# A change to a kernel

A Trainium2 kernel in Tile for eight cores. Each change is traced through the code before it is run; then its result is given, and at the end why.

## The inputs

From the reference program:

~~~python
D_MODEL = 2048
BATCH = 1
SEQ = 256
DEPTH = 1
CHUNK = 64
D_HGRN = D_MODEL // 2
HGRN_HEAD_DIM = 128
HGRN_HEADS = D_HGRN // HGRN_HEAD_DIM
D_POOL = D_MODEL - D_HGRN
POOL_WINDOWS = (2, 4, 8, 16)
N_POOL_GROUPS = len(POOL_WINDOWS)
POOL_GROUP_DIM = D_POOL // N_POOL_GROUPS
D_IN = 4 * D_HGRN + D_POOL
D_FF = 5632
RMS_EPS = 1e-6
kernel_name = "hymba_style_hgrn2_pool_macaron_block"
_drawn_inputs = setup_float32
def setup_float32(seed: int = 0) -> dict:
    key = jax.random.key(0)
    ks = jax.random.split(key, 20)
    n = jax.random.normal
    def gain(k, d):
        return 1.0 + 0.02 * n(k, (DEPTH, d), jnp.float32)
    return {
        "x": n(ks[0], (BATCH, SEQ, D_MODEL), jnp.float32),
        "ffn1_pre_g": gain(ks[1], D_MODEL),
        "ffn1_w_gate": n(ks[2], (DEPTH, D_MODEL, D_FF), jnp.float32) * D_MODEL ** -0.5,
        "ffn1_w_up": n(ks[3], (DEPTH, D_MODEL, D_FF), jnp.float32) * D_MODEL ** -0.5,
        "ffn1_w_down": n(ks[4], (DEPTH, D_FF, D_MODEL), jnp.float32) * D_FF ** -0.5,
        "ffn1_post_g": gain(ks[5], D_MODEL),
        "mix_pre_g": gain(ks[6], D_MODEL),
        "w_in": n(ks[7], (DEPTH, D_MODEL, D_IN), jnp.float32) * D_MODEL ** -0.5,
        "hgrn_lb_logits": n(ks[8], (DEPTH + 1, D_HGRN), jnp.float32),
        "hgrn_g_norm": gain(ks[9], HGRN_HEAD_DIM),
        "w_pool": n(ks[10], (DEPTH, N_POOL_GROUPS, POOL_GROUP_DIM, POOL_GROUP_DIM), jnp.float32) * POOL_GROUP_DIM ** -0.5,
        "pool_scale": gain(ks[11], D_POOL),
        "w_out": n(ks[12], (DEPTH, D_MODEL, D_MODEL), jnp.float32) * D_MODEL ** -0.5,
        "mix_post_g": gain(ks[13], D_MODEL),
        "ffn2_pre_g": gain(ks[14], D_MODEL),
        "ffn2_w_gate": n(ks[15], (DEPTH, D_MODEL, D_FF), jnp.float32) * D_MODEL ** -0.5,
        "ffn2_w_up": n(ks[16], (DEPTH, D_MODEL, D_FF), jnp.float32) * D_MODEL ** -0.5,
        "ffn2_w_down": n(ks[17], (DEPTH, D_FF, D_MODEL), jnp.float32) * D_FF ** -0.5,
        "ffn2_post_g": gain(ks[18], D_MODEL),
    }
def setup_float32(seed=0):
    import zlib
    import numpy as np
    out = dict(_drawn_inputs(seed))
    spreads = {}
    factors = {'ffn1_pre_g': 3.28,
     'ffn1_post_g': 4.731,
     'hgrn_g_norm': 24.148,
     'pool_scale': 18.369,
     'mix_post_g': 10.977,
     'ffn2_pre_g': 18.521,
     'ffn2_post_g': 35.168}
    for name, (base, spread) in spreads.items():
        noise = np.random.default_rng([zlib.crc32(name.encode()), seed]).standard_normal(out[name].shape)
        drawn = base * np.exp(spread * noise) if base else spread * noise
        out[name] = __import__('jax').numpy.asarray(drawn.astype(out[name].dtype))
    for name, factor in factors.items():
        out[name] = (out[name] * factor).astype(out[name].dtype)
    return out
def setup_inputs():
    return {k: jnp.asarray(v).astype(jnp.bfloat16) for k, v in setup_float32(0).items()}
~~~

## The kernel

This version passes the check below. Parts that the changes do not touch are left out, as marked.

~~~python
import numpy as np
import ml_dtypes
from contextlib import ExitStack
import concourse.tile as tile
import concourse.bass as bass
from concourse import mybir
BF = mybir.dt.bfloat16
F32 = mybir.dt.float32
ALU = mybir.AluOpType
ACT = mybir.ActivationFunctionType
ENG = mybir.EngineType
GROUPS = [list(range(8))]
# ... lines 13 to 36 left out
    for lv in range(7):
# ... lines 38 to 55 left out
class Sched:
    def __init__(self):
        self.free = dict(T=0.0, V=0.0, A=0.0, G=0.0, N=0.0)
        self.now = 0.0
# ... lines 60 to 63 left out
    def spawn(self, gen, prio, at=0.0):
        self.n += 1
        th = [gen, prio, self.n, None, at]
        self.step(th, None)
# ... lines 68 to 81 left out
    def set(self, key, t):
        self.flags[key] = t
        for th in self.parked.pop(key, ()):
            th[3], th[4] = "N", max(self.now, t)
            self.q.append(th)
# ... lines 87 to 98 left out
def kernel(tc, ins, outs):
# ... lines 100 to 105 left out
    V, A, G, T, D = nc.vector, nc.scalar, nc.gpsimd, nc.tensor, nc.sync
    with ExitStack() as es:
        wp = es.enter_context(tc.tile_pool(name="w", bufs=1))
        sp = es.enter_context(tc.tile_pool(name="s", bufs=1))
        tp = es.enter_context(tc.tile_pool(name="t", bufs=2))
# ... lines 111 to 113 left out
        def bank(shape, dt=F32):
            return pp.tile(shape, dt, name="bank", tag="bank")
        gu = wp.tile([128, 16, 1408], BF, name="gu")
        wd = wp.tile([128, 6, 2048], BF, name="wd")
        win = wp.tile([128, 16, 768], BF, name="win")
        wo = wp.tile([128, 2, 2048], BF, name="wo")
        xb = [xp.tile([128, 2048], BF, name=f"xb{h}") for h in range(2)]
        cst = sp.tile([128, C_N], BF, name="cst")
        ident = cst[:, 0:128]
        gp16 = sp.tile([16, 128], BF, name="gp16")
# ... lines 124 to 133 left out
        def load(o, i, depth=None):
            ins_ = D.dma_start(out=o, in_=i)
            if depth and len(paced) >= depth:
                tc.add_manual_dep(
                    ins_.ins,
                    paced[-depth].ins.name,
# ... lines 140 to 143 left out
        def load_gu(n, k0, k1, depth=None):
            for k in range(k0, k1):
                for j, w in enumerate(("gate", "up")):
                    src = ins[f"ffn{n}_w_{w}"][0].rearrange("(k p) f -> p k f", p=128)
                    load(gu[:, k, j * 704 : (j + 1) * 704], src[:, k], depth)
        wd2 = win[:].rearrange("p k f -> p (k f)").rearrange("p (r f) -> p r f", r=8)
        def load_wd2(depth=None):
            src = ins["ffn2_w_down"][0].rearrange("(r q) f -> r q f", r=8)
            for c in range(3):
                p = 96 if c == 2 else 128
                sc = src[:, 256 * c : 256 * c + 2 * p].rearrange("r (p k) f -> p r (k f)", k=2)
                for r in range(0, 8, 2):
                    load(wd2[0:p, r : r + 2, c * 512 : (c + 1) * 512], sc[:, r : r + 2], depth)
        wv = ins["w_in"][0].rearrange("(k p) c -> p k c", p=128)
        def load_win(depth, i):
            o, n, c0 = ((0, 128, pid * 128 + 1024), (128, 128, pid * 128), (256, 128, pid * 128 + 2048), (384, 128, pid * 128 + 3072), (512, 256, grp * 256 + 4096))[i]
            for k in range(0, 16, 4):
                load(win[:, k : k + 4, o : o + n], wv[:, k : k + 4, bass.ds(c0, n)], depth)
        def load_wo(depth):
# ... lines 163 to 170 stand in the diff
        load(xb[1][:], ins["x"][0, 128:256])
        load_gu(1, 4, 9)
        pid = D.partition_id()
        grp = nc.s_assert_within(pid >> 1, 0, 3)
        load_gu(1, 9, 10)
        load(ones[:], ones_d[:, :])
        load_gu(1, 10, 11)
        for h in range(2):
            xv = ins["x"][0][bass.ds(pid * 16 + h * 128, 16), :].rearrange("t (b c) -> b t c", b=8)
            load(xsb[:, h], xv)
            load_gu(1, 11 + h, 12 + h)
        for i, nm in enumerate(("ffn1_post_g", "mix_pre_g", "mix_post_g", "ffn2_pre_g")):
            load(g5[:, i], ins[nm][0].rearrange("(b c) -> b c", b=8))
# ... lines 184 to 186 left out
        wd1 = ins["ffn1_w_down"][0]
        for k in range(6):
            p = 128 if k < 5 else 64
            load(wd[0:p, k], wd1[k * 128 : k * 128 + p], 4)
            if k == 1:
                load(lbl[:], ins["hgrn_lb_logits"][:, :])
                load(psc[:], ins["pool_scale"][:, :])
            if k == 3:
                load(gnb[:], ins["hgrn_g_norm"][:].partition_broadcast(128))
        load_win(4, 0)
        load_win(4, 1)
        load_win(4, 2)
        load_win(4, 3)
        load(cst[:, 256:], cst_d[:, 256:])
        load_win(4, 4)
        load(gp2[:], ins["ffn2_post_g"][0][bass.ds(pid * 256, 256)].partition_broadcast(128))
# ... lines 203 to 227 stand in the diff
        xres = [xsb[:, 0], xsb[:, 1]]
        xg = [None, None]
        gx = [None, None]
        mix = {}
        S = Sched()
        LAT = 0.2
        def op(eng, ready, dur, fn):
            now = yield (eng, ready)
            fn()
            S.free[eng] = now + dur
            return now + dur + LAT
        def mm(n):
            return n / 1950.0
        def v1(n):
            return 0.075 + n * 1.04e-3
        def v2(n):
            return 0.075 + n * 0.52e-3
        def ac(n):
            return 0.09 + n * 0.83e-3
        def gp(n):
            return 0.12 + n * 2.0e-3
        def either(ready, n, fv, fa):
            if max(S.free["A"], ready) <= max(S.free["V"], ready):
                t = yield from op("A", ready, ac(n), fa)
            else:
                t = yield from op("V", ready, v1(n), fv)
            return t
        def copy_any(ready, n, o, i):
            t = yield from either(ready, n, lambda: V.tensor_copy(o, i), lambda: A.copy(o, i))
            return t
        def rms_pow(ready, ms_ap, scale, eps, r, n=1):
            v = tp.tile([128, n], F32, name=f"rv{n}")
            t = yield from op(
                "V", ready, v1(n), lambda: V.tensor_scalar(out=v[:], in0=ms_ap, scalar1=scale, scalar2=eps, op0=ALU.mult, op1=ALU.add)
            )
            m = mhalf[:] if n == 1 else mhalf[:].to_broadcast([128, n])
            t = yield from op("G", t, 0.45 + 2e-3 * n, lambda: G.tensor_tensor(out=r, in0=v[:], in1=m, op=ALU.pow))
            return t
        def x_prep(h, ready):
            for q in range(4):
                yield from x_quad(h, q, ready[q // 2])
        def x_quad(h, q, ready):
            box = {}
            def f():
                box["ps"] = bank([128, 4, 128], BF)
                for j in range(4):
                    kt = q * 4 + j
                    T.transpose(box["ps"][:, j], xb[h][:, kt * 128 : (kt + 1) * 128], ident)
            t = yield from op("T", ready, 4 * mm(128), f)
            def fv():
                V.tensor_tensor(
                    out=xT1[h][:, q * 4 : q * 4 + 4],
                    in0=box["ps"][:],
                    in1=gT[:, q * 4 : q * 4 + 4].unsqueeze(2).to_broadcast([128, 4, 128]),
                    op=ALU.mult,
                )
            def fa():
                for j in range(4):
                    kt = q * 4 + j
# ... lines 287 to 292 stand in the diff
                t = yield from op("A", t, 4 * ac(128), fa)
            S.set(("xT", h, q), t)
        def x_stats(h, ready):
            junk = tp.tile([128, 2048], BF, name="ysb")
            ss = sp.tile([128, 1], F32, name=f"ss0{h}")
            t = yield from op("A", ready, ac(2048), lambda: A.activation(junk[:], xb[h][:], ACT.Square, accum_out=ss[:]))
            r = sp.tile([128, 1], F32, name=f"r0{h}")
            t = yield from rms_pow(t, ss[:], 1.0 / 2048, EPS, r[:])
            S.set(("r", 0, h), t)
            mix["r", 0, h] = r[:]
        CW = (256, 256, 192)
        def ffn(st, h, lhs, k_major):
            banks = [None] * 3
            def gmm(k, c):
                if banks[c] is None:
                    banks[c] = bank([128, 512])
                w = CW[c]
                T.matmul(
                    banks[c][:, 0 : 2 * w].rearrange("p (a b) -> p a b", a=2),
                    lhsT=lhs(k),
                    rhs=gu[:, k].rearrange("p (a b) -> p a b", a=2)[:, :, c * 256 : c * 256 + w],
# ... lines 314 to 325 left out
            seen = set()
# ... lines 327 to 373 left out
        def final(h, b, t):
# ... lines 375 to 377 left out
            tv = yield from op("V", t, v1(256), lambda: V.tensor_tensor(out=yg[:], in0=b[:], in1=gp2[:], op=ALU.mult))
            ta = yield from op("A", t, ac(256) + 0.1, lambda: A.activation(junk[:], b[:], ACT.Square, accum_out=ss[:]))
            incs = []
            def f1():
                incs.append(cc.remote_dma_broadcast_einops(ag[h][:], yg[:], remote_sem=semof["y", h], repeat="R p f -> S p R f"))
            def f2():
                incs.append(cc.remote_dma_broadcast_einops(sst[h][:], ss[:], remote_sem=semof["y", h], repeat="R p f -> S p R f"))
                cc.wait_inc(semof["y", h], sum(incs), acquire=[ag[h][:], sst[h][:]])
            yield from op("G", tv, 0.3, f1)
            t = yield from op("G", ta, 0.3, f2)
            t = t + 2.3
            s1 = sp.tile([128, 1], F32, name=f"s1{h}")
            rr = sp.tile([128, 1], F32, name=f"rr{h}")
            t = yield from op(
                "V", t, 0.1, lambda: V.tensor_reduce(out=s1[:], in_=sst[h][:, :, 0], axis=mybir.AxisListType.X, op=ALU.add)
            )
            if h == 1:
                rt = sp.tile([128, 1], F32, name="rt")
                t = yield from op("A", t, 0.1, lambda: A.activation(rt[:], s1[:], ACT.Sqrt, scale=4.0 / 2048, bias=eps4[:]))
                t = yield from op("V", t, 0.08, lambda: V.reciprocal(rr[:], rt[:]))
            else:
                t = yield from rms_pow(t, s1[:], 4.0 / 2048, 4.0 * EPS, rr[:])
            yf = ag[h][:].rearrange("p r c -> p (r c)")
            xf = x2f[h][:].rearrange("p r c -> p (r c)")
            xo = tp.tile([128, 2048], BF, name="ysb")
            ys = tp.tile([128, 2048], BF, name="ysb") if h else None
            rows = slice(h * 128, (h + 1) * 128)
            def stt(e, lo, hi):
                e.scalar_tensor_tensor(out=xo[:, lo:hi], in0=yf[:, lo:hi], scalar=rr[:], in1=xf[:, lo:hi], op0=ALU.mult, op1=ALU.add)
            def put(lo, hi):
                D.dma_start(out=out[0, rows, lo:hi], in_=xo[:, lo:hi])
            if h == 0:
                for lo in range(0, 2048, 512):
                    yield from op("V", t, v1(512), lambda: stt(V, lo, lo + 512))
# ... lines 412 to 426 stand in the diff
            else:
                t = yield from copy_any(t, 512, y[:, c * 512 : (c + 1) * 512], b[:])
            S.set(("y", st, h, c), t)
        def h_chunk(st, h, c, b, hT, t):
            w, o = CW[c], c * 256
            sg = tp.tile([128, 256], BF, name="sg")
            yield ("flag", ("r", st, h))
            r = mix["r", st, h]
            t = yield from op("A", max(t, S.now), ac(w), lambda: A.activation(sg[:, 0:w], b[:, 0:w], ACT.Silu, scale=r))
            t = yield from op(
                "V",
                t,
                v1(w) + 0.06,
                lambda: V.scalar_tensor_tensor(
                    out=hh[h][:, o : o + w], in0=b[:, w : 2 * w], scalar=r, in1=sg[:, 0:w], op0=ALU.mult, op1=ALU.mult
# ... lines 442 to 445 left out
            def f():
                box["ps"] = bank([128, 2, 128], BF)
                for j in range(2):
                    cols = hh[h][:, o + j : o + w : 2] if st == 2 else hh[h][:, o + j * 128 : o + (j + 1) * 128]
                    T.transpose(box["ps"][0:p, j], cols, ident)
            t = yield from op("T", t, 2 * mm(128), f)
            if st == 2:
                hs = sp.tile([128, 2, 128], BF, name=f"hs{h}{c}")
                t = yield from copy_any(t, 256, hs[0:p], box["ps"][0:p])
                def fsend():
                    sem = semof[f"h{c}", h]
                    dst = hag[h][c][0:p]
                    inc = cc.remote_dma_broadcast_einops(
                        dst, hs[0:p].rearrange("p a b -> p (a b)"), remote_sem=sem, repeat="R p f -> S p R f"
                    )
                    cc.wait_inc(sem, inc, acquire=[dst])
                t = yield from op("G", t, 0.3, fsend)
                t += 2.6
                if c == 2:
                    yield from op("G", t - 2.6, 0.3, mix["x2", h])
            else:
                t = yield from copy_any(t, 256, hT[:, c * 2 : c * 2 + 2], box["ps"][:])
            S.set(("hT", st, h, c), t)
            if (st, h, c) == (2, 1, 2):
                dz = sp.tile([128, 1], F32, name="dz")
                yield from op("A", S.now + 2.0, 1.3, lambda: A.activation(dz[:], eps4[:], ACT.Sqrt))
        def c_send(st, h, y):
            total = 0
            for c in range(4):
                yield ("flag", ("y", st, h, c))
# ... lines 476 to 478 left out
                piece = a2a[h][b0 * 16 : (c + 1) * 32]
                src = y[:, b0 * 256 : (c + 1) * 512].rearrange("p (b c) -> p b c", c=256)
                def f():
                    return cc.remote_dma_broadcast_einops(
                        piece, src, remote_sem=semof["a", st, h], rearrange="R (S p) b c -> S (b p) R c"
                    )
                incs = []
# ... lines 486 to 492 stand in the diff
                cc.wait_inc(semof["g", st, h], inc, acquire=[o])
            t = yield from op("G", t, 0.1, f)
            return t + 2.6
        def chain(st, h, t):
            a, half = a2a[h], st != 1
            box = {}
            def fs():
                box["s"] = bank([128, 256])
                for i in range(8):
                    T.matmul(box["s"][:], lhsT=ident, rhs=a[:, i], start=i == 0, stop=i == 7)
# ... lines 503 to 506 left out
            t = yield from op("A", t3, ac(256) + 0.1, lambda: A.activation(junk[:], s3[:], ACT.Square, accum_out=s4[:, 0:1]))
            yield ("flag", "setup1")
            S.spawn(chain_side(st, h, s3, t3, box, s4), h - 6)
            def f():
                box["b"] = bank([128, 1])
                T.matmul(box["b"][:], lhsT=ones[:], rhs=s4[:, 0:1], start=True, stop=True)
# ... lines 513 to 516 left out
            x1 = sp.tile([128, 256], BF if st else F32, name=f"x{st}_{h}")
            def fx():
                V.scalar_tensor_tensor(out=x1[:], in0=box["yg"][:], scalar=r[:], in1=xres[h], op0=ALU.mult, op1=ALU.add)
                xres[h] = x1[:]
            if st == 0:
                yield ("flag", ("side", st, h))
            w = sp.tile([128, 3], F32, name=f"w{h}")
            def fw():
                m = box["mp"]
                V.tensor_scalar(out=w[:, 0:1], in0=m[:, 1:2], scalar1=r[:], scalar2=m[:, 0:1], op0=ALU.mult, op1=ALU.add)
                V.tensor_scalar(out=w[:, 1:2], in0=w[:, 0:1], scalar1=r[:], scalar2=m[:, 2:3], op0=ALU.mult, op1=ALU.add)
# ... lines 528 to 530 left out
            def fr1():
                t = yield from op("V", max(tr, S.now), 0.33, fw)
                t = yield from op(
                    "V",
                    t - LAT,
                    0.07,
                    lambda: V.tensor_scalar(out=v[:], in0=w[:, 1:2], scalar1=0.0, scalar2=EPS, op0=ALU.max, op1=ALU.add),
                )
                tg = yield from op("G", t, 0.5, lambda: G.tensor_tensor(out=r1[:], in0=v[:], in1=mhalf[:], op=ALU.pow))
                return t, tg, r1
            if st == 0:
                t, tg, _ = yield from fr1()
            xn = tp.tile([128, 256], BF, name="xn")
            xp_ = tp.tile([128, 256], F32, name="xpre") if st == 0 else xn
            yield ("flag", ("xg", st, h))
            yield ("flag", ("yg2", st, h))
            t = yield from op(
                "V",
                max((t if st == 0 else tr) - LAT, S.now),
                v1(256),
                lambda: V.scalar_tensor_tensor(out=xp_[:], in0=box["yg2"][:], scalar=r[:], in1=xg[h][:], op0=ALU.mult, op1=ALU.add),
            )
            if st == 0:
                t = yield from op(
                    "V", tg, 0.2, lambda: V.tensor_scalar(out=xn[:], in0=xp_[:], scalar1=r1[:], scalar2=None, op0=ALU.mult)
                )
            else:
                S.spawn(chain_r1(st, h, fr1), h - 5)
            def ft():
                box["ps"] = bank([128, 2, 128], BF)
                for ct in range(2):
                    T.transpose(box["ps"][:, ct], xn[:, ct * 128 : (ct + 1) * 128], ident)
            t = yield from op("T", t, 2 * mm(128), ft)
            m = tp.tile([128, 16, 2, 8], BF, name="m")
            t = yield from op(
                "V",
                t,
                0.2,
# ... lines 569 to 574 stand in the diff
            if st == 0:
                yield from make_xg(1, h, x1[:], t)
            else:
                def fs2():
                    inc = cc.remote_dma_broadcast_einops(
                        x2f[h][:], x1[:], remote_sem=semof["x", h], repeat="R (b t) c -> S (R t) b c", sizes=dict(b=8)
                    )
                    cc.wait_inc(semof["x", h], inc, acquire=[x2f[h][:]])
                mix["x2", h] = fs2
        def chain_r1(st, h, fr1):
            yield ("flag", ("side", st, h))
            _, t, r1 = yield from fr1()
            def f():
                inc = cc.remote_dma_broadcast_einops(
# ... lines 589 to 595 stand in the diff
            box["yg"] = yg = tp.tile([128, 256], F32, name="yg")
            t = yield from op("V", t, v1(256), lambda: V.tensor_tensor(out=yg[:], in0=s3[:], in1=gall[:, 2 * st], op=ALU.mult))
            junk = tp.tile([128, 256], BF, name="jk")
            junk2 = tp.tile([128, 256], BF, name="jk2")
            box["yg2"] = yg2 = tp.tile([128, 256], F32, name="yg2")
            S.spawn(chain_yg2(st, h, yg, yg2, t), h - 6)
            ta = yield from op("A", t, ac(256) + 0.1, lambda: A.activation(junk[:], yg[:], ACT.Square, accum_out=s4[:, 2:3]))
            yield ("flag", ("xg", st, h))
            tv = yield from op(
                "V",
                t - LAT,
                v1(256) + 0.1,
                lambda: V.scalar_tensor_tensor(
                    out=junk2[:], in0=s3[:], scalar=2.0, in1=gx[h][:], op0=ALU.mult, op1=ALU.mult, accum_out=s4[:, 1:2]
                ),
            )
            yield ("flag", ("xg", st, h))
            def f():
                box["mp"] = bank([128, 3])
                T.matmul(box["mp"][:], lhsT=ones[:], rhs=s4[:, 1:4], start=True, stop=True)
            tm = yield from op("T", max(ta, tv), 0.1, f)
            S.set(("side", st, h), tm)
        def chain_yg2(st, h, yg, yg2, t):
            t = yield from op("G", t, gp(256), lambda: G.tensor_tensor(out=yg2[:], in0=yg[:], in1=gall[:, 2 * st + 1], op=ALU.mult))
            S.set(("yg2", st, h), t)
        def make_xg(st, h, x, t):
            w = sp.tile([128, 256], F32, name=f"xg{h}")
            junk = tp.tile([128, 256], BF, name="jk3")
            yield from op(
                "A", t, ac(256) + 0.1, lambda: A.activation(junk[:], x, ACT.Square, accum_out=stt4[h][:, st % 2, 3:4])
            )
            t = yield from op("G", t, gp(256), lambda: G.tensor_tensor(out=w[:], in0=x, in1=gall[:, 2 * st + 1], op=ALU.mult))
            xg[h] = w
            w2 = sp.tile([128, 256], F32, name=f"gx{h}")
            t = yield from op("G", t, gp(256), lambda: G.tensor_tensor(out=w2[:], in0=x, in1=gall[:, 2 * st], op=ALU.mult))
            gx[h] = w2
            S.set(("xg", st, h), t)
        def lhs_ag(h):
            def f(k):
                b, ct = k // 2, k % 2
                return ag[h][:].rearrange("p r (t j) -> p (r t) j", j=16)[:, :, ct * 8 + b]
            return f
        def setup0():
            V.memset(warm[:], 0.0)
            A.activation(hh[0][:, 0:8], warm[:, 0:8], ACT.Silu)
            V.memset(mhalf[:], -0.5)
            V.memset(eps4[:], 4.0 * EPS)
            wb = bank([128, 512])
            for _ in range(5):
                T.matmul(wb[:], lhsT=warm[:, 0:128], rhs=warm[:], start=True, stop=True)
# ... lines 646 to 656 stand in the diff
                def f():
                    box["b"] = bank([128, (i1 - i0) * 256])
                    T.matmul(
                        box["b"][:], lhsT=cst[0:8, C_SEL : C_SEL + 128], rhs=g5[:, i0:i1].rearrange("p a b -> p (a b)"), start=True, stop=True
                    )
                t1 = yield from op("T", t, mm(512), f)
                yield from copy_any(t1, 512, gall[:, i0:i1].rearrange("p a b -> p (a b)"), box["b"][:])
            t1 = S.now
            for h in range(2):
                S.spawn(make_xg(0, h, xsb[:, h], t1), 3)
            S.set("setup1", S.now + 1)
        def setup2(t):
            box = {}
            def f():
                box["l"] = bank([128, 2], BF)
                T.transpose(box["l"][:], lbl[:], ident[0:2, 0:2])
                box["p"] = bank([128, 1])
                T.matmul(box["p"][:], lhsT=psc[:], rhs=cst[0:1, C_SEL : C_SEL + 1], start=True, stop=True)
# ... lines 675 to 677 left out
            B = sp.tile([128, 1], F32, name="Bc")
            Ac = sp.tile([128, 1], F32, name="Ac")
            nB = sp.tile([128, 1], F32, name="nB")
# ... lines 681 to 686 left out
            t = yield from op("A", t, 0.2, lambda: A.activation(d[:], d[:], ACT.Tanh, scale=0.5))
            def f2():
                V.tensor_scalar(out=B[:], in0=d[:], scalar1=-0.25, scalar2=0.25, op0=ALU.mult, op1=ALU.add)
                V.tensor_scalar(out=Ac[:], in0=d[:], scalar1=0.25, scalar2=0.75, op0=ALU.mult, op1=ALU.add)
                V.tensor_scalar(out=nB[:], in0=d[:], scalar1=0.25, scalar2=-0.25, op0=ALU.mult, op1=ALU.add)
            t = yield from op("V", t, 0.4, f2)
            mix.update(A=Ac, B=B, nB=nB, psc=pscT)
            S.set("setup2", t)
        def filler(n):
            fb = bank([128, 512])
            for _ in range(n):
                T.matmul(fb[:], lhsT=warm[:, 0:128], rhs=warm[:], start=True, stop=True)
        def mt(shape, dt, name):
            return mix["pool"].tile(shape, dt, name=name)
        def proj(h, o, n, token_major, t):
            lhs = lhs_ag(h)
            box = {}
            def f(k):
                if k == 0:
                    box["b"] = bank([128, n])
                w = win[:, k, o : o + n]
                if token_major:
                    T.matmul(box["b"][:], lhsT=lhs(k), rhs=w, start=k == 0, stop=k == 15)
                else:
                    T.matmul(box["b"][:], lhsT=w, rhs=lhs(k), start=k == 0, stop=k == 15)
            for k in range(0, 16, 2):
                t2 = yield from op("T", max(t, arr["win", o]), 2 * mm(n), lambda: (f(k), f(k + 1)))
            return box["b"], t2
# ... lines 715 to 771 stand in the diff
            yield ("flag", ("v", h))
            def f2():
                box["c"] = bank([128, 128])
                T.matmul(box["c"][:], lhsT=klt[:], rhs=mix["v", h][:], start=True, stop=True)
            t = yield from op("T", t, mm(128), f2)
            stt = sp.tile([128, 128], BF, name="state")
            t = yield from op("A", t, ac(128), lambda: A.copy(stt[:], box["c"][:]))
            mix["state"] = stt
            S.set("state", t)
        def m_v(h, b, t):
            v = mt([128, 128], BF, "v")
            t1 = yield from op("A", t, ac(128), lambda: A.copy(v[:], b[:]))
            mix["v", h] = v
            S.set(("v", h), t1)
        def m_g(h, b, t):
            gs = mt([128, 128], F32, "gs")
            t1 = yield from op("A", t, ac(128), lambda: A.activation(gs[:], b[:], ACT.Silu))
            t1 = yield from op("G", max(t1, arr["gnb"]), gp(128), lambda: G.tensor_tensor(out=gs[:], in0=gs[:], in1=gnb[:], op=ALU.mult))
            mix["gs", h] = gs
            S.set(("gs", h), t1)
        def m_u(h, t):
            ub, t1 = yield from proj(h, 512, 256, True, t)
            S.spawn(m_pool(h, ub, t1), h - 2)
        def m_pool(h, b, t):
            u = sp.tile([128, 256], BF, name=f"u{h}")
            t = yield from op("A", t, ac(256), lambda: A.copy(u[:], b[:]))
            mix["u", h] = u
            S.set(("u", h), t)
            if h == 1:
                yield ("flag", ("u", 0))
            box = {}
            def f1():
                box["p"] = bank([128, 2, 128])
                for c in range(2):
                    T.matmul(box["p"][:, c], lhsT=u[:, c * 128 : (c + 1) * 128], rhs=ptm[:, h], start=True, stop=h == 0)
                    if h == 1:
                        T.matmul(box["p"][:, c], lhsT=mix["u", 0][:, c * 128 : (c + 1) * 128], rhs=ptm[:, 2], start=False, stop=True)
            t = yield from op("T", t, (2 + 2 * h) * mm(128), f1)
            pl = mt([128, 2, 128], BF, "pl")
            t = yield from op("A", t, ac(256), lambda: A.copy(pl[:], box["p"][:]))
            def f2():
                box["y"] = bank([128, 128])
                for c in range(2):
                    T.matmul(box["y"][:], lhsT=wpl[:, c], rhs=pl[:, c], start=c == 0, stop=c == 1)
            t = yield from op("T", t, 2 * mm(128), f2)
            oT = mix["oT", h]
            t = yield from op("A", t, ac(128), lambda: A.activation(oT[:, 1], box["y"][:], ACT.Copy, scale=mix["psc"][:]))
            S.set(("pool", h), t)
        def mixer(h):
# ... lines 821 to 829 stand in the diff
            mix["qb", h] = qb
            S.set(("qb", h), t1)
            vb, t1 = yield from proj(h, 256, 128, True, t)
            S.spawn(m_v(h, vb, t1), h - 2)
# ... lines 834 to 841 stand in the diff
                box = {}
                def f():
                    box["g"] = bank([128, 4, 128])
# ... lines 845 to 851 stand in the diff
                tt[j] = yield from op(
                    "V",
                    t1,
                    v1(512),
                    lambda: V.tensor_tensor(
# ... lines 857 to 859 left out
                        op=ALU.mult,
                    ),
                )
            yield ("flag", ("v", h))
            if h == 1:
                yield ("flag", "state")
            v = mix["v", h]
            def fo(j):
# ... lines 868 to 874 stand in the diff
                t = yield from op("T", tt[j], 5 * mm(128), lambda: fo(j))
            ob = box["o"]
            junk = mt([128, 128], BF, "jo")
            sso = mt([128, 1], F32, "sso")
            t = yield from op("A", t, ac(128) + 0.1, lambda: A.activation(junk[:], ob[:], ACT.Square, accum_out=sso[:]))
            ro = sp.tile([128, 1], F32, name=f"ro{h}")
            t = yield from rms_pow(t, sso[:], 1.0 / 128, EPS, ro[:])
            yr = mt([128, 128], BF, "yr")
            yield ("flag", ("gs", h))
            t = yield from op(
                "V",
                t,
                v1(128),
                lambda: V.scalar_tensor_tensor(out=yr[:], in0=ob[:], scalar=ro[:], in1=mix["gs", h][:], op0=ALU.mult, op1=ALU.mult),
            )
            def ft():
                box["t"] = bank([128, 128], BF)
                T.transpose(box["t"][:], yr[:], ident)
            t = yield from op("T", t, mm(128), ft)
            t = yield from op("V", t, v1(128), lambda: V.tensor_copy(oT[:, 0], box["t"][:]))
            yield ("flag", ("pool", h))
            t = max(t, S.now)
            y = tp.tile([128, 2048], BF, name="ysb")
            for c in range(4):
                def fw(j):
                    if j == 1:
                        box["w"] = bank([128, 512])
                    T.matmul(box["w"][:], lhsT=oT[:, j], rhs=wo[:, j, c * 512 : (c + 1) * 512], start=j == 1, stop=j == 0)
                for j in (1, 0):
                    t1 = yield from op("T", max(t, arr["wo"]), mm(512), lambda: fw(j))
                S.spawn(evac(1, h, c, y, box["w"], t1), h - 4)
            yield from c_send(1, h, y)
        def late_loads():
            yield ("flag", ("gu done", 0, 1))
            load_gu(2, 0, 16, 4)
            px.__exit__(None, None, None)
            mix["pool"] = es.enter_context(tc.tile_pool(name="m", bufs=2, reuse_waits="tile"))
            S.set("mpool", S.now)
            yield ("flag", ("u", 1))
            load_wd2(3)
        def half_thread(h):
            yield from ffn(0, h, lambda k: xT1[h][:, k], h == 0)
            S.spawn(mixer(h), h - 2)
            yield ("flag", ("ag", 1, h))
# ... lines 919 to 940 stand in the diff
            S.spawn(setup2(33.0), 3)
            for h in range(2):
                S.spawn(half_thread(h), h)
            S.spawn(late_loads(), 2)
            S.run()
~~~

## The check

Each version is built for the chip and then run in the instruction-level simulator with its race detector on. The run must end, and the outputs must be finite and agree with the reference within bounds. A version can fail by a data race, a semaphore race, a deadlock, NaN or inf, wrong values, a read of memory that it has not written, or a refusal by the build. The simulator fills memory that was never written with NaN and refuses most reads of bytes that still belong to an earlier tile. Tile gives a tile its slot at its first write; tiles of one tag take their slots in the order in which the code first writes them, while other ready work may be reordered; a deadlock over slots is found when the kernel is built.

## Change 1, to the kernel above

~~~diff
--- before.py
+++ after.py
@@ -163,8 +163,20 @@
             for c in range(2):
                 for j in range(2):
                     load(wo[:, j, c * 1024 : (c + 1) * 1024], ins["w_out"][0][bass.ds(pid * 128 + j * 1024, 128), c * 1024 : (c + 1) * 1024], depth)
+        a2a = [sp.tile([128, 8, 256], BF, name=f"a2a{h}") for h in range(2)]
+        ag = [sp.tile([128, 8, 256], BF, name=f"ag{h}") for h in range(2)]
+        rtok = [sp.tile([128, 8, 1], F32, name=f"rtok{h}") for h in range(2)]
+        sst = [sp.tile([128, 8, 1], F32, name=f"sst{h}") for h in range(2)]
+        x2f = a2a
+        hag = [[wd[:, h * 3 + c].rearrange("p (r f) -> p r f", r=8) for c in range(3)] for h in range(2)]
+        cc = es.enter_context(
+            tc.collective(replica_groups=GROUPS, shared_outs=[t[:] for t in a2a + ag + rtok + sst + [wd]], sems=20)
+        )
+        keys = [(kind, st, h) for st in range(2) for h in range(2) for kind in ("a", "g")]
+        keys += [(kind, h) for kind in ("r", "x", "h0", "h1", "h2", "y") for h in range(2)]
+        semof = dict(zip(keys, cc.sems))
+        A.dma_start(out=gp16[:], in_=ins["ffn1_pre_g"][0].rearrange("(k p) -> k p", p=128))
         A.dma_start(out=cst[:, 0:256], in_=cst_d[:, 0:256])
-        A.dma_start(out=gp16[:], in_=ins["ffn1_pre_g"][0].rearrange("(k p) -> k p", p=128))
         for c in range(2):
             load(xb[0][:, c * 1024 : (c + 1) * 1024], ins["x"][0, 0:128, c * 1024 : (c + 1) * 1024])
         load_gu(1, 0, 4)
@@ -203,25 +215,12 @@
         load(ptm[:].rearrange("p a b -> p (a b)"), pt_d[:, :, :].rearrange("g p c -> (g p) c")[bass.ds(pid * 128, 128), :])
         load(wpl[:], ins["w_pool"][0, 0].rearrange("(j p) d -> p j d", p=128))
         load_wo(4)
-        a2a = [sp.tile([128, 8, 256], BF, name=f"a2a{h}") for h in range(2)]
-        ag = [sp.tile([128, 8, 256], BF, name=f"ag{h}") for h in range(2)]
-        rtok = [sp.tile([128, 8, 1], F32, name=f"rtok{h}") for h in range(2)]
-        sst = [sp.tile([128, 8, 1], F32, name=f"sst{h}") for h in range(2)]
-        x2f = a2a
-        hag = [[wd[:, h * 3 + c].rearrange("p (r f) -> p r f", r=8) for c in range(3)] for h in range(2)]
-        cc = es.enter_context(
-            tc.collective(replica_groups=GROUPS, shared_outs=[t[:] for t in a2a + ag + rtok + sst + [wd]], sems=20)
-        )
-        keys = [(kind, st, h) for st in range(2) for h in range(2) for kind in ("a", "g")]
-        keys += [(kind, h) for kind in ("r", "x", "h0", "h1", "h2", "y") for h in range(2)]
-        semof = dict(zip(keys, cc.sems))
         eps4 = sp.tile([128, 1], F32, name="eps4")
         mhalf = sp.tile([128, 1], F32, name="mhalf")
         gall = sp.tile([128, 4, 256], BF, name="gall")
         gT = sp.tile([128, 16], F32, name="gT")
         xT1 = [xp.tile([128, 16, 128], BF, name=f"xT1_{h}") for h in range(2)]
-        xk = [sp.tile([128, 7, 128], BF, name="xk")] * 2
-        xq = [sp.tile([128, 8, 128], BF, name="xq")] * 2
+        ff = [sp.tile([128, 64 >> lv, 4], F32, name=f"ff{lv}") for lv in range(7)]
         hh = [sp.tile([128, 768], BF, name=f"hh{h}") for h in range(2)]
         stt4 = [sp.tile([128, 2, 4], F32, name=f"stt4{h}") for h in range(2)]
         warm = sp.tile([128, 512], BF, name="warm")
@@ -287,6 +286,8 @@
                     A.activation(xT1[h][:, kt], box["ps"][:, j], ACT.Copy, scale=gT[:, kt : kt + 1])
             S.spawn(x_evac(h, q, t, fv, fa), h - 4)
         def x_evac(h, q, t, fv, fa):
+            yield ("flag", "gT")
+            t = max(t, S.now)
             if q % 2 == 0:
                 t = yield from op("V", t, v1(512), fv)
             else:
@@ -412,15 +413,17 @@
                     yield from op("N", S.now, 0, lambda: None)
                 put(0, 2048)
                 return
-            c1, c2, c3 = 768, 1280, 2048
-            yield from op("V", t, v1(c1), lambda: stt(V, 0, c1))
-            put(0, c1)
-            for lo, hi in ((c1, c2), (c2, c3)):
-                ta = yield from op("A", t, ac(hi - lo), lambda: A.activation(ys[:, lo:hi], yf[:, lo:hi], ACT.Copy, scale=rr[:]))
-                yield from op(
-                    "V", ta, v2(hi - lo), lambda: V.tensor_tensor(out=xo[:, lo:hi], in0=ys[:, lo:hi], in1=xf[:, lo:hi], op=ALU.add)
-                )
-                put(lo, hi)
+            def piece(e, lo, hi):
+                if e == "A":
+                    ta = yield from op("A", t, ac(hi - lo), lambda: A.activation(ys[:, lo:hi], yf[:, lo:hi], ACT.Copy, scale=rr[:]))
+                    yield from op(
+                        "V", ta, v2(hi - lo), lambda: V.tensor_tensor(out=xo[:, lo:hi], in0=ys[:, lo:hi], in1=xf[:, lo:hi], op=ALU.add)
+                    )
+                else:
+                    yield from op(e, t, v1(hi - lo) if e == "V" else gp(hi - lo), lambda: stt(V if e == "V" else G, lo, hi))
+                yield from op("N", S.now, 0, lambda: put(lo, hi))
+            for e, lo, hi in (("G", 1600, 2048), ("A", 512, 1056), ("A", 1056, 1600), ("V", 0, 512)):
+                S.spawn(piece(e, lo, hi), -6)
         def evac(st, h, c, y, b, t):
             if c == 3:
                 t = yield from op("A", t, ac(512), lambda: A.copy(y[:, 1536:2048], b[:]))
@@ -486,7 +489,7 @@
                 t = yield from op("G", S.now, 0.3, lambda: incs.append(f()))
                 total += incs[0]
             cc.wait_inc(semof["a", st, h], total, acquire=[a2a[h][:]])
-            S.spawn(chain(st, h, S.now + (2.1 if st else 2.6)), h - 6)
+            S.spawn(chain(st, h, S.now + {(0, 0): 2.6, (0, 1): 4.0}.get((st, h), 2.1)), h - 6)
         def c_gather(st, h, o, i, t, pat="R p f -> S p R f", **kw):
             def f():
                 inc = cc.remote_dma_broadcast_einops(o, i, remote_sem=semof["g", st, h], repeat=pat, **kw)
@@ -569,6 +572,8 @@
                 lambda: V.tensor_copy(m[:].rearrange("p t c b -> p c b t"), box["ps"][:].rearrange("p c (b t) -> p c b t", b=8)),
             )
             t = yield from c_gather(st, h, ag[h][:], m[:].rearrange("p t c b -> p (t c b)"), t)
+            if st == 1:
+                S.set(("agsent", h), S.now)
             S.set(("ag", st, h), t)
             t = S.now + 0.5
             t = yield from op("V", t, v1(256), fx)
@@ -589,7 +594,8 @@
                     rtok[h][:], r1[:], remote_sem=semof["r", h], repeat="R (b t) c -> S (R t) b c", sizes=dict(b=8)
                 )
                 cc.wait_inc(semof["r", h], inc, acquire=[rtok[h][:]])
-            t = yield from op("G", t, 0.3, f)
+            yield ("flag", ("agsent", h))
+            t = yield from op("G", max(t, S.now), 0.3, f)
             mix["r", 2, h] = rtok[h][:, 0]
             S.set(("r", 2, h), t + 3.0)
         def chain_side(st, h, s3, t, box, s4):
@@ -646,11 +652,16 @@
             G.memset(wd[64:128, 5, :], 0.0)
             for h in range(2):
                 G.memset(hh[h][:, 704:768], 0.0)
-            G.memset(xk[0][:], 0.0)
-            G.memset(xq[0][:], 0.0)
-            gps = bank([128, 16], BF)
-            T.transpose(gps[:], gp16[:], ident[0:16, 0:16])
-            V.tensor_copy(gT[:], gps[:])
+            for f in ff:
+                G.memset(f[:], 1.0)
+        def setup_g(t):
+            box = {}
+            def f():
+                box["g"] = bank([128, 16], BF)
+                T.transpose(box["g"][:], gp16[:], ident[0:16, 0:16])
+            t = yield from op("T", t, 0.05, f)
+            t = yield from op("V", t, 0.1, lambda: V.tensor_copy(gT[:], box["g"][:]))
+            S.set("gT", t)
         def setup1(t):
             for i0, i1 in ((0, 2), (2, 4)):
                 box = {}
@@ -715,57 +726,74 @@
         def m_prod(h, fb, t):
             th = mt([128, 128], F32, "th")
             t = yield from op("A", t, ac(128), lambda: A.activation(th[:], fb[:], ACT.Tanh, scale=0.5))
-            P = mt([128, 128], F32, "P")
             kT = mt([128, 128], BF, "kT")
-            yield from op(
-                "A", t, ac(128), lambda: A.activation(kT[:], th[:], ACT.Identity, scale=mix["nB"][:], bias=mix["B"][:])
-            )
             t = yield from op(
                 "V",
                 t,
-                v1(128),
-                lambda: V.tensor_scalar(out=P[:], in0=th[:], scalar1=mix["B"][:], scalar2=mix["A"][:], op0=ALU.mult, op1=ALU.add),
+                v1(128) + 0.05,
+                lambda: V.tensor_scalar(
+                    out=ff[0][:, :, 1:3],
+                    in0=th[:].rearrange("p (b s) -> p b s", s=2),
+                    scalar1=mix["B"][:],
+                    scalar2=mix["A"][:],
+                    op0=ALU.mult,
+                    op1=ALU.add,
+                ),
+            )
+            tk = yield from op(
+                "A", t - 0.3, ac(128), lambda: A.activation(kT[:], th[:], ACT.Identity, scale=mix["nB"][:], bias=mix["B"][:])
             )
             mix["kT", h] = kT
+            def fe():
+                for lv in range(6):
+                    src = ff[lv][:].rearrange("p (b s) x -> p b s x", s=2)
+                    V.tensor_tensor(out=ff[lv + 1][:, :, 1:3], in0=src[:, :, :, 1], in1=src[:, :, :, 2], op=ALU.mult)
+            te = yield from op("V", t - LAT, 0.65, fe)
+            S.spawn(m_side(h, kT, mix["ks", h], 2, 6 if h else 7, max(tk, te), "k"), h - 2)
             yield ("flag", ("qb", h))
             qb = mix["qb", h]
             qT = mt([128, 128], BF, "qT")
-            t = yield from op("A", max(t - 0.2, S.now), ac(128), lambda: A.copy(qT[:], qb[:]))
+            qp = mix["qp", h]
+            tq = max(te, S.now)
+            yield from op("A", tq, ac(128), lambda: A.copy(qT[:], qb[:]))
             mix["qT", h] = qT
-            Sx = mix["Sx", h]
-            for lv in range(7):
+            t = yield from op(
+                "V",
+                S.now,
+                v1(128) + 0.05,
+                lambda: V.tensor_tensor(
+                    out=qp[:, 0].rearrange("p (b s) -> p b s", s=2),
+                    in0=ff[0][:, :, 1:3],
+                    in1=qb[:].rearrange("p (b s) -> p b s", s=2),
+                    op=ALU.mult,
+                ),
+            )
+            yield from m_side(h, qp[:, 0], qp[:, 1:], 0, 7 if h else 6, t, "q")
+        def m_side(h, first, rest, x0, n, t, key):
+            src = first[:]
+            for lv in range(n):
                 m = 1 << lv
-                def sides(ap):
-                    w = ap.rearrange("p (b s m) -> p b s m", s=2, m=m)
-                    return w[:, :, 0], w[:, :, 1]
-                Pl, Pr = sides(P[:])
-                Sl, Sr = sides(Sx[:])
-                kl, _ = sides(kT[:])
-                _, qr = sides(qT[:])
-                xkl, _ = sides(xk[h][:, lv])
-                _, xqr = sides(xq[h][:, lv])
-                nb = 64 // m
-                def f():
-                    if lv == 0:
-                        V.tensor_copy(xkl, kl)
-                    else:
-                        V.tensor_tensor(out=xkl, in0=Sl, in1=kl, op=ALU.mult)
-                    V.tensor_tensor(out=xqr, in0=Pr, in1=qr, op=ALU.mult)
-                    V.tensor_tensor(out=Sl, in0=Sl, in1=Pr[:, :, m - 1 : m].to_broadcast([128, nb, m]), op=ALU.mult)
-                    V.tensor_tensor(out=Pr, in0=Pr, in1=Pl[:, :, m - 1 : m].to_broadcast([128, nb, m]), op=ALU.mult)
-                t = yield from op("V", t - LAT, 0.67, f)
-            if h == 1:
-                t = yield from op("V", t - LAT, v1(128), lambda: V.tensor_tensor(out=xq[h][:, 7], in0=P[:], in1=qT[:], op=ALU.mult))
-            S.set(("prod", h), t)
-            if h == 0:
+                dst = rest[:, lv]
+                def f(e):
+                    e.tensor_tensor(
+                        out=dst.rearrange("p (b s m) -> p b s m", s=2, m=m),
+                        in0=src.rearrange("p (b s m) -> p b s m", s=2, m=m),
+                        in1=ff[lv][:, :, x0 : x0 + 2].unsqueeze(3).to_broadcast([128, 64 // m, 2, m]),
+                        op=ALU.mult,
+                    )
+                if max(t, S.free["V"]) + 0.25 <= max(t, S.free["G"]) + 0.5:
+                    t = yield from op("V", t - LAT, v1(128), lambda: f(V))
+                else:
+                    t = yield from op("G", t, gp(128), lambda: f(G))
+                src = dst
+            S.set(("side" + key, h), t)
+            if h == 0 and key == "k":
                 yield from m_state(h, t)
         def m_state(h, t):
-            kl = mt([128, 128], BF, "kl")
-            t = yield from op("G", t, 0.38, lambda: G.tensor_tensor(out=kl[:], in0=mix["Sx", h][:], in1=mix["kT", h][:], op=ALU.mult))
             box = {}
             def f():
                 box["b"] = bank([128, 128], BF)
-                T.transpose(box["b"][:], kl[:], ident)
+                T.transpose(box["b"][:], mix["ks", h][:, 6], ident)
             t = yield from op("T", t, mm(128), f)
             klt = mt([128, 128], BF, "klt")
             t = yield from op("A", t, ac(128), lambda: A.copy(klt[:], box["b"][:]))
@@ -821,9 +849,9 @@
             yield ("flag", "mpool")
             yield ("flag", "setup2")
             t = yield ("flag", ("ag", 0, h))
-            mix["Sx", h] = Sx = mt([128, 128], F32, "Sx")
+            mix["ks", h] = mt([128, 7, 128], BF, "ks")
+            mix["qp", h] = mt([128, 8, 128], BF, "qp")
             mix["oT", h] = oT = mt([128, 2, 128], BF, "oT")
-            yield from op("G", t - 2, 0.3, lambda: G.memset(Sx[:], 1.0))
             fb, t1 = yield from proj(h, 0, 128, False, t)
             S.spawn(m_prod(h, fb, t1), h - 2)
             qb, t1 = yield from proj(h, 128, 128, False, t)
@@ -834,8 +862,10 @@
             gb, t1 = yield from proj(h, 384, 128, True, t)
             S.spawn(m_g(h, gb, t1), h - 2)
             S.spawn(m_u(h, t), h - 1.5)
-            yield ("flag", ("prod", h))
+            yield ("flag", ("sidek", h))
+            yield ("flag", ("sideq", h))
             t = S.now
+            ks, qp = mix["ks", h], mix["qp", h]
             Sm = mt([128, 8, 128], BF, "S")
             tt = [None, None]
             for j in (0, 1):
@@ -845,7 +875,8 @@
                     for i in range(4):
                         lv = j * 4 + i
                         if lv < 7:
-                            T.matmul(box["g"][:, i], lhsT=xk[h][:, lv], rhs=xq[h][:, lv], start=True, stop=True)
+                            kl = ks[:, lv - 1] if lv else mix["kT", h][:]
+                            T.matmul(box["g"][:, i], lhsT=kl, rhs=qp[:, lv], start=True, stop=True)
                         else:
                             T.matmul(box["g"][:, i], lhsT=mix["kT", h][:], rhs=mix["qT", h][:], start=True, stop=True)
                 t1 = yield from op("T", t, 4 * mm(128), f)
@@ -868,7 +899,7 @@
                 if j == 0:
                     box["o"] = bank([128, 128])
                     if h == 1:
-                        T.matmul(box["o"][:], lhsT=xq[h][:, 7], rhs=mix["state"][:], start=True, stop=False)
+                        T.matmul(box["o"][:], lhsT=qp[:, 7], rhs=mix["state"][:], start=True, stop=False)
                 for lv in range(j * 4, j * 4 + 4):
                     T.matmul(box["o"][:], lhsT=Sm[:, lv], rhs=v[:], start=(lv == 0 and h == 0), stop=lv == 7)
             for j in range(2):
@@ -919,22 +950,23 @@
             yield from ffn(2, h, lhs_ag(h), h == 0)
         arr = {}
         for k in range(16):
-            arr["gu", 0, k] = 4.75 + 1.092 * k + (1.6 if k >= 4 else 0) + (0.8 if k >= 10 else 0)
-            arr["gu", 2, k] = 62.5 + 1.4 * k
-        for k in range(6):
-            arr["wd", 0, k] = 23.6 + 1.59 * (k + 1)
-        for c in range(3):
-            arr["wd", 2, c] = 87.0 + 4.5 * c
-        for o, t in ((0, 37.2), (128, 41.5), (256, 45.5), (384, 50.0), (512, 55.0)):
+            arr["gu", 0, k] = 5.2 + 1.092 * k + (1.6 if k >= 4 else 0) + (0.8 if k >= 10 else 0)
+            arr["gu", 2, k] = 59.3 + 1.5 * k
+        for k, t in enumerate((25.9, 27.5, 29.3, 31.0, 32.7, 33.5)):
+            arr["wd", 0, k] = t
+        for c, t in enumerate((87.0, 90.5, 94.0)):
+            arr["wd", 2, c] = t
+        for o, t in ((0, 36.4), (128, 40.5), (256, 43.7), (384, 46.6), (512, 53.0)):
             arr["win", o] = t
         arr["gnb"] = 40.0
-        arr["wo"] = 60.0
+        arr["wo"] = 58.0
         with tc.manual_schedule(engines={ENG.PE, ENG.DVE, ENG.Activation, ENG.Pool, ENG.SP}):
             setup0()
-            S.free["T"] = 2.6
+            S.free["T"] = 2.8
             S.filler = filler
-            S.spawn(x_prep(0, (2.8, 3.6)), 0)
-            S.spawn(x_prep(1, (9.7, 9.7)), 1)
+            S.spawn(setup_g(3.3), -1)
+            S.spawn(x_prep(0, (3.3, 4.1)), 0)
+            S.spawn(x_prep(1, (10.05, 10.05)), 1)
             S.spawn(x_stats(0, 6.5), 2)
             S.spawn(x_stats(1, 11.5), 2)
             S.spawn(setup1(30.0), 1)
~~~

### Trace

1. The hunks, in order.
 - The shared tiles (a2a, ag, rtok, sst, hag) and `tc.collective(...)` move ahead of the loads, and the two `A.dma_start` loads swap.
 - `xk`/`xq` give way to `ff`, seven F32 tiles `[128, 64 >> lv, 4]`.
 - `x_evac` waits on flag "gT".
 - `final` for h=1 splits into four spawned pieces on G, A and V.
 - The `chain` start delay changes.
 - Flag "agsent" is set in `chain` and awaited in `chain_r1`.
 - `setup0` fills `ff`, and the gT transpose moves to `setup_g`.
 - `m_prod`, `m_side` and `m_state` are rewritten over `ks` and `qp`. `mixer` allocates these and waits on "sidek" and "sideq", and the score and state matmuls read them.
 - The `arr` numbers and spawn times change.

2. Collective. `keys` holds 2·2·2 = 8 plus 6·2 = 12, which is 20 and equals `sems=20`. `wd` exists before the moved block, and the other shared tiles are made inside it. Could a peer write `hag`, which lies in `wd`, over the `ffn1_w_down` loads that now follow the entry? A peer's st 2 send needs its `ag` gather of st 1 from this core. That gather follows this core's a2a, which follows the down matmuls that read `wd`. `G.memset(wd[64:128, 5, :], 0.0)` already stood after the entry. The order comes from the data chain, so the move exposes nothing.

3. gT. `setup_g` is spawned at 3.3 with priority -1 and `x_prep(0)` at 3.3 with priority 0, so its transpose is issued first. Its `V.tensor_copy(gT[:], ...)` precedes `S.set("gT", t)`. Every `fv` and `fa` runs after `yield ("flag", "gT")`, so no read is traced ahead of the write. Both operands, `gp16` and `ident`, are DMA-loaded earlier in the code. The evacuations are delayed by a fraction of a microsecond, so the banks of the first quads are not held long.

4. `ff` contents. `setup0` writes 1.0 everywhere, and later writes touch only columns 1:3, so columns 0 and 3 stay 1. `ff[0][:, b, 1:3]` takes f[2b], f[2b+1]. `fe` at lv=0: `src` is `[128, 32, 2, 4]`, and `src[..., 1] * src[..., 2]` is `[128, 32, 2]`, which fills `ff[1][:, :, 1:3]`. At lv=5: `ff[5]` has 2 blocks, giving `[128, 1, 2]` into `ff[6]`. All seven levels are written; column 1 is the left half's product and column 2 the right's.

5. Key side. `x0 = 2` gives the pair (right product, 1): left elements are multiplied by the right half's product. After step lv the suffix spans a block of 2^(lv+1). h=0 runs n=7 and fills `ks[0..6]`; h=1 runs n=6 and fills `ks[0..5]`. Scores read `ks[:, lv - 1]` for lv 1..6, so at most 5, and `kT` at lv 0. `m_state` reads index 6 for h=0 only. No unwritten byte is read.

6. Query side. `qp[:, 0]` is f·q, and `x0 = 0` gives (1, left product), an inclusive prefix. h=0 runs n=6 and fills `qp[1..6]`; h=1 runs n=7 and fills `qp[7]`, read only under `if h == 1`. Suffix times prefix is the product of f over s+1..t, the wanted decay. The old zeros in `xk` and `xq` are gone, so does the level's mask alone exclude left-left pairs? The mask's construction and operand are in left-out lines. A mask that picks left-to-right pairs of one block suffices; nothing printed shows another.

7. Operands. For lv=3, `in1` is `[128, 8, 2]` unsqueezed to `[128, 8, 2, 8]`, matching `b s m` = 8·2·8 = 128. That is three free dims with a zero step last. At lv=6 it is 1·2·64. The G variant reads and writes only SBUF. The V product with `qb` has one PSUM input. `A.copy(qT, qb)` and that V read share a bank, and Tile serializes different engines within one tensor.

8. `ff` is shared by both halves with no flag between them. Could `m_prod(1)` be traced ahead of `m_side` of h=0, which would read the wrong f? `m_prod(1)` needs ("ag", 0, 1), hence the h=1 down projection: 6·4 matmuls of 512, about 6.3 µs behind h=0 on T. The added 4.0 against 2.6 delay gives 1.4 more. From ag of h=0, the tanh, `ff`, `fe` and 13 short side steps over V and G take about 6 to 7 µs. The h=1 write comes at roughly 6.3 + 1.4 + 1.5, about 9 µs. Priorities h-2 favour half 0. The margin is modest but positive; once traced in that order, Tile's WAR tracking holds the write.

9. Slots. Tags `ks` and `qp` have two buffers and one tile per half, so no slot is awaited. Space: added 2·(1792+2048) + about 2048 = 9728 B, removed 2·(512+512+256) + 3840 = 6400 B, a difference of about 3.3 KB in tile bytes. The total cannot be formed from the printed lines. `qb`'s bank is held until the V product; that depends only on the earlier `fb` chain, so no cycle is visible.

10. `final`, h=1. The ranges 0:512, 512:1056, 1056:1600 and 1600:2048 cover the row once. `piece` binds e, lo, hi as arguments, and `t` is no longer rebound. `xo` and `ys` need both `ysb` slots; final(0)'s `put(0, 2048)` releases the earlier tile and is due several microseconds before. `stt(G, ...)` reads SBUF only. The Trainium skill does not list this instruction for GpSimd; nothing shown refuses it.

11. "agsent" is set right after `c_gather` returns, for st == 1, and `chain_r1` is spawned only for st != 0. Each awaited key is set, for both h; the G queue gets the gather first and rtok second. No cycle arises.

12. Weighing. The algebra, shapes and initialisations close. The riskiest new access is the h=1 write of `ff[0][:, :, 1:3]` against h=0's side reads. Program order from the later ("ag", 0, 1) flag keeps it behind, and Tile's tracking does the rest. Residual risks are that margin, the unseen mask and bank pressure. The forecast is a pass.

Verdict before the run: it passes the check (chance of passing: 72 in 100).

### Result

The version was refused by the build.

~~~text
ValueError: I-1553: Engine Pool is invalid for TensorScalarPtr instruction. Must be DVE. A scalar_tensor_tensor runs only on the Vector engine (DVE), and the compiler refuses the program. Use nc.vector.scalar_tensor_tensor
~~~

## Trying a fix

The message says that engine Pool is invalid for the TensorScalarPtr instruction and that a scalar_tensor_tensor runs only on DVE. In `final` for h=1, the new spawn list holds `("G", 1600, 2048)`. In `piece`, "G" takes the else branch, where `stt(V if e == "V" else G, lo, hi)` becomes `G.scalar_tensor_tensor` with the pointer scalar `rr[:]`. That else line of the change sets off the refusal. Step 10 noticed the instruction on G but let it stand. The repair has to form `yf * rr + xf` over 1600:2048 with instructions Pool takes. Two `tensor_tensor` calls do so, with `rr` broadcast as `rms_pow` broadcasts `mhalf`, and keep the piece on G. The other printed compute calls on G are `tensor_tensor` and `memset`; this slip occurs nowhere else.

~~~diff
--- before.py
+++ after.py
@@ -420,6 +420,16 @@
                         "V", ta, v2(hi - lo), lambda: V.tensor_tensor(out=xo[:, lo:hi], in0=ys[:, lo:hi], in1=xf[:, lo:hi], op=ALU.add)
                     )
+                elif e == "G":
+                    tg = yield from op(
+                        "G",
+                        t,
+                        gp(hi - lo),
+                        lambda: G.tensor_tensor(out=ys[:, lo:hi], in0=yf[:, lo:hi], in1=rr[:].to_broadcast([128, hi - lo]), op=ALU.mult),
+                    )
+                    yield from op(
+                        "G", tg, gp(hi - lo), lambda: G.tensor_tensor(out=xo[:, lo:hi], in0=ys[:, lo:hi], in1=xf[:, lo:hi], op=ALU.add)
+                    )
                 else:
-                    yield from op(e, t, v1(hi - lo) if e == "V" else gp(hi - lo), lambda: stt(V if e == "V" else G, lo, hi))
+                    yield from op("V", t, v1(hi - lo), lambda: stt(V, lo, hi))
                 yield from op("N", S.now, 0, lambda: put(lo, hi))
             for e, lo, hi in (("G", 1600, 2048), ("A", 512, 1056), ("A", 1056, 1600), ("V", 0, 512)):
~~~

Pool now receives only `tensor_tensor` over SBUF operands, a kind the kernel already gives it. Columns 1600:2048 of `ys` are used by no other piece, and no tile is added. The bf16 rounding in `ys` matches what the A pieces already do. The refusal came at build, so it may hide faults behind it: the order of the shared `ff` writes, the unseen mask, slot waits and the SBUF total. These weigh more than the patch itself. Chance of passing: 76 in 100.

The patched version passed the check.

The run confirms that the build accepts the two Pool `tensor_tensor` calls and that the outputs stay within bounds in the simulator; the patched version was not run on a chip. The patch cures the fault for the check and keeps the four pieces and their engines. It gives up the single fused instruction for 1600:2048 and adds a rounding of the product in `ys`.

## Why change 1 failed

The rule that decides the case comes from the builder's message: a `scalar_tensor_tensor` is accepted on the Vector engine alone. Where its operands lie does not enter into it. Before change 1, both tails of `final` passed `V` as the engine argument of `stt`, so the free parameter `e` never brought Pool to this instruction.

On a chip. The build refuses this version, so no program exists and nothing reaches a chip.

The trace in hindsight. Step 10 reached the faulty line and let it through: "The Trainium skill does not list this instruction for GpSimd; nothing shown refuses it." A missing prohibition was taken as permission, and "reads SBUF only" as enough for legality.

The printed kernel gave the warning. Every other printed `scalar_tensor_tensor` is issued on `V`: `hh`, `x1`, `xp_`, `junk2`, `yr`. Pool's printed compute there is only `memset` and `tensor_tensor`.

Step 12 then dropped the point from its risks and ranked the `ff` reuse between halves as the riskiest. The patched version keeps that code and passed the check, so the runs bore out no second fault.

To carry over. When a change moves an existing instruction to another engine through an engine parameter, check that the new engine accepts this very instruction. An earlier call on that engine is evidence for it, and the lack of one is a reason to look further, not a fault in itself. For `scalar_tensor_tensor`, the builder accepts only the Vector engine.
